# A change to a kernel

A Trainium2 kernel in Tile. Each change is traced through the code before it is run; then its result is given, and at the end why.

## The inputs

From the reference program:

~~~python
D_MODEL = 1024
BATCH = 1
SEQ = 512
DEPTH = 1
SSM_GROUP = 16
SSM_WIDTH = D_MODEL // 2
SSM_GROUPS = SSM_WIDTH // SSM_GROUP
SSM_STATE = 64
CONV_WIDTH = D_MODEL
CONV_K = 3
D_FF = 4 * D_MODEL
NORM_EPS = 1e-6
DT_MIN = 1e-3
DT_MAX = 1e-1
SPLIT_SIZES = (SSM_WIDTH, CONV_WIDTH, CONV_WIDTH, CONV_WIDTH, D_MODEL, D_MODEL)
IN_COLS = sum(SPLIT_SIZES)
SPLIT_POINTS = tuple(int(v) for v in np.cumsum(SPLIT_SIZES)[:-1])
CTX_LEN = 256
GRID_W = 64
MIX_W = D_MODEL
F_W = MIX_W // 2
F_GROUPS = 4
F_GROUP_W = F_W // F_GROUPS
DN_W = MIX_W - F_W
DN_HEADS = 4
DK = DN_W // DN_HEADS
DV = DN_W // DN_HEADS
QK_W = DN_HEADS * DK
V_W = DN_HEADS * DV
CONV_CH = 2 * QK_W + V_W
W_IN = F_W + CONV_CH + V_W + 4 * DN_HEADS
CHUNK = 64
N_GROUPS = 4
EXPERTS_PER_GROUP = 8
N_EXPERTS = N_GROUPS * EXPERTS_PER_GROUP
TOP_K = 2
D_EXPERT = D_MODEL // 2
MOE_BLOCK = 128
EPS = 1e-6
_drawn_inputs = setup_inputs
def setup_inputs(seed=0):
    out = dict(first_inputs(seed))
    for name, value in second_inputs(seed + 1).items():
        if name != "x":
            out[name + "_2"] = value
    return out
def setup_inputs(seed=0):
    import zlib
    import numpy as np
    out = dict(_drawn_inputs(seed))
    spreads = {}
    factors = {'lam_re': 64.0,
     'lam_im': 30.208,
     'log_dt': 28.752,
     'ssm_b_re': 39.779,
     'ssm_b_im': 31.544,
     'ssm_c_re': 38.712,
     'ssm_c_im': 40.552,
     'conv_b': 4.546,
     'norm_mlp_g': 2.725,
     'ctx_2': 5.347,
     'c_ctx_2': 8.0,
     'b_mod_2': 4.131,
     'norm1_g_2': 7.313,
     'onorm_g_2': 8.0,
     'norm2_g_2': 4.418,
     'b_group_2': 8.0,
     'b_router_2': 25.938,
     'final_g_2': 8.456}
    for name, (base, spread) in spreads.items():
        noise = np.random.default_rng([zlib.crc32(name.encode()), seed]).standard_normal(out[name].shape)
        drawn = base * np.exp(spread * noise) if base else spread * noise
        out[name] = __import__('jax').numpy.asarray(drawn.astype(out[name].dtype))
    for name, factor in factors.items():
        out[name] = (out[name] * factor).astype(out[name].dtype)
    return out
~~~

## The kernel

This version passes the check below. Parts that the changes do not touch are left out, as marked.

~~~python
import math
import numpy as np
from contextlib import ExitStack
from functools import partial
import concourse.bass as bass
from concourse import mybir
F32 = mybir.dt.float32
F32R = mybir.dt.float32r
BF16 = mybir.dt.bfloat16
I32 = mybir.dt.int32
AF = mybir.ActivationFunctionType
ALU = mybir.AluOpType
PSUM = bass.MemoryType.PSUM
P = 128
D = 1024
T = 512
KD = D // P
MAGIC = 1.5 * 2.0 ** 23
FILL = 1
NW = 15
NA = 5
# ... lines 22 to 27 left out
def consts_np():
    f32 = np.float32
    p = np.arange(P)
    q = p % 64
    j64 = np.arange(64)
    j32 = np.arange(32)
    parts = {}
    parts["ident"] = np.eye(P)
    same = (p[:, None] // 64) == (p[None, :] // 64)
    parts["triF"] = same & (p[:, None] <= p[None, :])
    parts["triB"] = same & (p[:, None] >= p[None, :])
    parts["same"] = same
    parts["triS"] = p[:, None] < p[None, :]
    parts["mS0"] = j64[None, :] < q[:, None]
    parts["mS1"] = j64[None, :] > q[:, None]
    parts["mI0"] = j64[None, :] >= q[:, None]
    parts["mI1"] = j64[None, :] <= q[:, None]
    odd = (p // 32) % 2
    parts["qm"] = np.stack([odd - 1.0, -1.0 * odd, 1.0 - odd, odd], 1)
    parts["pm"] = np.stack([(p // 16) % 2 == 0, (p // 16) % 2 == 1], 1)
# ... lines 48 to 53 stand in the diff
        cols += v.shape[1]
    out["c_pack"] = np.concatenate([v.astype(f32) for v in parts.values()], 1)
    def cs(num, den):
        a = 2 * np.pi * ((num % den).astype(np.float64)) / den
        return np.cos(a).astype(f32), np.sin(a).astype(f32)
    c, s = cs(p[:, None] * p[None, :], P)
    out["c_dft1"] = np.concatenate([c, s], 1)
    t = np.arange(256)
    d2 = np.zeros((P, 2, 2, 2, 256), f32)
    for par in range(2):
        c, s = cs(t[:, None] * (2 * t[None, :] + par), T)
        for tau in range(2):
            d2[:, tau, par, 0] = c[tau * P:(tau + 1) * P]
            d2[:, tau, par, 1] = -s[tau * P:(tau + 1) * P]
    out["c_dft2"] = d2.reshape(P, 2048)
    return out, off
CONSTS, COFF = consts_np()
class Kern:
    def __init__(self, tc, es, ins):
        self.tc, self.nc, self.es, self.ins = tc, tc.nc, es, ins
# ... lines 74 to 79 stand in the diff
    def pool(self, name, bufs=1, space=None, es=None, **kw):
        es = es or self.es
        if space is None:
            return es.enter_context(self.tc.tile_pool(name=name, bufs=bufs, **kw))
        return es.enter_context(self.tc.tile_pool(name=name, bufs=bufs, space=space, **kw))
# ... lines 85 to 115 left out
    def dense(self, w, aH, aL, consume, c0, ncols, r0=0, kt=8, fill=0, begun=()):
        m = 0
        for c in range(c0, c0 + ncols, 256):
            for H, L, *b in begun[m:] or self.weights(w, r0, kt, c, 256):
                ps = b[0] if b else self.pp.tile([P, T], F32, tag="acc", bufs=3, name=self.nm("acc"))
# ... lines 121 to 124 left out
    def split(self, src, H, L):
        self.nc.scalar.copy(H, src)
        self.nc.vector.tensor_sub(L, src, f(H))
    def rsqrt(self, out, v, w, q, scale, eps):
        V = self.nc.vector
        V.tensor_scalar(w, v, scale * 64 / 9, eps * 64 / 9, op0=ALU.mult, op1=ALU.add)
        V.tensor_scalar(out.bitcast(I32), w.bitcast(I32), -0.5, 1597463007.0, op0=ALU.mult, op1=ALU.add)
# ... lines 132 to 134 left out
        V.scalar_tensor_tensor(out, q, 5.0, out, op0=ALU.add, op1=ALU.mult)
        V.tensor_mul(q, out, out)
        V.scalar_tensor_tensor(q, q, -4.5 / 64, w, op0=ALU.mult, op1=ALU.mult)
        V.scalar_tensor_tensor(out, q, 1.5, out, op0=ALU.add, op1=ALU.mult)
# ... lines 139 to 142 left out
    def spread(self, ps, r, nt):
        nc = self.nc
        pt = self.pp.tile([P, T], F32, tag="tp", bufs=1, name=self.nm("tp"))
        nc.tensor.transpose(pt[:nt, :P], r, self.ident)
        rt = self.cp.tile([4, P], F32, tag="rt", bufs=2, name=self.nm("rt"))
        nc.vector.tensor_copy(rt[:nt], pt[:nt, :P])
        for t in range(nt):
            nc.tensor.matmul(ps[:, t * P:(t + 1) * P], self.ident[:nt, t:t + 1].broadcast_to([nt, P]), rt[:nt],
                             start=True, stop=True, skip_group_check=True)
    def small4(self, n=4):
        return [self.cp.tile([P, n], F32, tag=f"sm{n}{i}", bufs=2, name=self.nm("sm")) for i in range(3)]
    def exp_small(self, pool, out, x, shape, tag):
# ... lines 155 to 158 left out
        ki = pool.tile(shape, I32, tag=tag + "i", name=self.nm("ei"))
# ... lines 160 to 195 left out
    def vectors(self):
        nc, ins = self.nc, self.ins
        tes = ExitStack()
        tp = self.pool("setup", es=tes)
# ... lines 200 to 224 left out
        pt = self.pp.tile([P, T], F32, tag="tp", bufs=1, name=self.nm("tp"))
# ... lines 226 to 230 left out
        pt = self.pp.tile([P, T], F32, tag="tp", bufs=1, name=self.nm("tp"))
# ... lines 232 to 240 left out
            pt = self.pp.tile([P, T], F32, tag="acc", bufs=3, name=self.nm("acc"))
# ... lines 242 to 262 left out
    def s5_prep(self, kp, sp):
# ... lines 264 to 268 left out
        ldt, dt, mag, th, k, r, x2, s4, c4, tmp = (t(n) for n in
            ("ldt", "dt", "mag", "th", "kk", "rr", "x2", "s4", "c4", "tmp"))
        for g2 in range(2):
            src = ins["log_dt"][0].rearrange("(j g) -> g j", g=2)[g2:g2 + 1, :]
            nc.sync.dma_start(ldt[64 * g2:64 * g2 + 64, :], src.to_broadcast([64, 16]))
        V = nc.vector
# ... lines 275 to 279 left out
        V.tensor_scalar(k, k, MAGIC, None, op0=ALU.subtract)
# ... lines 281 to 287 left out
        V.tensor_scalar(q, r, 0.25, None, op0=ALU.mult)
# ... lines 289 to 293 left out
        V.scalar_tensor_tensor(s4, s4, 1.0, q, op0=ALU.add, op1=ALU.mult)
# ... lines 295 to 299 left out
        V.tensor_scalar(c4, c4, 1.0, None, op0=ALU.add)
# ... lines 301 to 330 left out
        V.tensor_tensor(fa, abB, f(ph).unsqueeze(2).broadcast_to(FS), op=ALU.mult)
        V.tensor_scalar(fb, fa, MAGIC, MAGIC, op0=ALU.add, op1=ALU.subtract)
        V.tensor_sub(fa, fa, fb)
        V.tensor_tensor(fb, abB, pl.unsqueeze(2).broadcast_to(FS), op=ALU.mult)
# ... lines 335 to 371 left out
    def s5(self, sp, u, zH, zL):
        nc = self.nc
        V, G = nc.vector, nc.gpsimd
        S = [P, T]
        def t(tag, bufs=1):
            return sp.tile(S, F32, tag=tag, bufs=bufs, name=self.nm(tag))
        st = {}
        for j in range(16):
# ... lines 380 to 405 left out
            zr, zi = m2, m4
# ... lines 407 to 433 left out
    def block1(self):
        nc, ins = self.nc, self.ins
        V, A = nc.vector, nc.scalar
        B = [P, KD, T]
# ... lines 438 to 463 left out
        cH = ap_.tile(B, F32R, tag="D", name="cH")
# ... lines 465 to 493 left out
        yb = a2.tile(B, F32, tag="F", name="yb")
        def take_yb(m, ps):
            A.copy(yb[:, m], ps)
        self.dense(ins["w_conv_out"][0], cH, cL, take_yb, 0, D, fill=1)
        def take_gc(m, ps):
            s = cv.tile([P, T], F32, tag="cg", bufs=3, name=self.nm("sg"))
            A.activation(s, ps, AF.Sigmoid, bias=b_in[:, 36 + m:37 + m])
            V.tensor_mul(yb[:, m], yb[:, m], s)
        self.dense(w_in, xH, xL, take_gc, 4608, D)
# ... lines 503 to 505 left out
        lp = tp = self.pool("late", es=aes)
        ya = lp.tile(B, F32, tag="G", name="ya")
        st = {}
        def take_gb(m, ps):
            s = tp.tile([P, T], F32, tag="sg", bufs=2, name=self.nm("sg"))
            A.activation(s, ps, AF.Sigmoid)
            st[m] = s
        self.fillers.append(self.mod((0, 1)))
# ... lines 514 to 518 left out
        mH = ap_.tile(B, F32R, tag="D", name="mH")
        mL = ap_.tile(B, F32R, tag="E", name="mL")
        def take_gs(m, ps):
            s = tp.tile([P, T], F32, tag="sg", bufs=2, name=self.nm("sg"))
            A.activation(s, ps, AF.Sigmoid, bias=b_in[:, 28 + m:29 + m])
            V.tensor_mul(s, s, ya[:, m])
            V.tensor_add(s, s, yb[:, m])
            self.split(s, mH[:, m], mL[:, m])
        self.dense(w_in, xH, xL, take_gs, 3584, D, fill=1)
# ... lines 528 to 531 left out
        self.hT = hT = hp.tile(B, F32, tag="hT", name="hT")
        self.sqa = hp.tile([P, T], F32, tag="sq", bufs=3, name="sqa")
        self.sqb = hp.tile([P, T], F32, tag="sq", bufs=3, name="sqb")
        self.to_cols(self.load_rows(ins["x"][0], "Z", a2), lambda k, pt: A.copy(hT[:, k], pt))
# ... lines 536 to 539 left out
        def take_h(m, ps):
            V.tensor_add(hT[:, m], ps, hT[:, m])
            A.activation(gH[:, m], hT[:, m], AF.Copy, scale=g[:, m:m + 1])
            V.scalar_tensor_tensor(gL[:, m], hT[:, m], g[:, m:m + 1], f(gH[:, m]), op0=ALU.mult, op1=ALU.subtract)
            if m == 0:
                A.activation(sq, hT[:, m], AF.Square)
            else:
                s = tp.tile([P, T], F32, tag="sg", bufs=2, name=self.nm("sg"))
                A.activation(s, hT[:, m], AF.Square)
                V.tensor_add(sq, sq, s)
        self.dense(ins["w_out"][0], mH, mL, take_h, 0, D)
# ... lines 551 to 556 stand in the diff
        gF = self.v["norm_final_g"]
        for gi in range(4):
            fH = ap_.tile(B, F32R, tag="D", name=self.nm("fH"))
            fL = ap_.tile(B, F32R, tag="E", name=self.nm("fL"))
            def take_f(m, ps):
                r = tp.tile([P, T], F32, tag="sg", bufs=2, name=self.nm("sg"))
# ... lines 563 to 565 left out
            self.dense(ins["w_ff1"][0], gH, gL, take_f, gi * D, D, fill=FILL)
            if gi == 0:
                ps = self.pp.tile([P, T], F32, tag="acc", bufs=3, name=self.nm("acc"))
                nc.tensor.matmul(ps, self.ones, sq, start=True, stop=True)
                w = tp.tile([P, T], F32, tag="sg", bufs=2, name=self.nm("sg"))
                V.tensor_scalar(w, ps, 1.0 / D, 1e-6, op0=ALU.mult, op1=ALU.add)
                V.reciprocal(v2, w)
            def take_o(m, ps):
                s = tp.tile([P, T], F32, tag="sg", bufs=2, name=self.nm("sg"))
                V.tensor_mul(s, ps, v2)
                V.tensor_add(hT[:, m], hT[:, m], s)
                if gi == 3:
                    for dst, sc in ((self.sqa, 1.0), (self.sqb, gF[:, m:m + 1])):
                        if m == 0:
                            A.activation(dst, hT[:, m], AF.Square, scale=sc)
                        else:
                            s = tp.tile([P, T], F32, tag="sg", bufs=2, name=self.nm("sg"))
                            A.activation(s, hT[:, m], AF.Square, scale=sc)
                            V.tensor_add(dst, dst, s)
            self.dense(ins["w_ff2"][0], fH, fL, take_o, 0, D, r0=gi * D, fill=FILL)
# ... lines 586 to 588 left out
    def bview(self, a, shape):
        return a.broadcast_to(shape)
    def setup2(self, tp):
        nc, ins = self.nc, self.ins
        cp = self.cp
        vr = tp.tile([P, P], F32, name="vr2")
# ... lines 595 to 605 left out
        gw = tp.tile([P, 8, 16], F32, name="gw")
# ... lines 607 to 612 left out
        al = tp.tile([P, 8], F32, name="al")
        nc.sync.dma_start(self.dtb, ins["dt_bias_2"].rearrange("l a h -> l (a h)").to_broadcast([P, 8]))
        nc.sync.dma_start(al, ins["a_log_2"].rearrange("l a h -> l (a h)").to_broadcast([P, 8]))
        self.exp_small(tp, self.ea, al, [P, 8], "ea")
# ... lines 617 to 621 left out
    def mod(self, ns):
        nc, ins = self.nc, self.ins
        with ExitStack() as es:
# ... lines 625 to 629 left out
            pt = self.pp.tile([P, T], F32, tag="tp", bufs=1, name=self.nm("tp"))
# ... lines 631 to 656 left out
                pt = self.pp.tile([P, T], F32, tag="tp", bufs=1, name=self.nm("tp"))
# ... lines 658 to 666 left out
        V, A = nc.vector, nc.scalar
# ... lines 668 to 670 left out
            ps = self.pp.tile([P, T], F32, tag="acc", bufs=3, name=self.nm("acc"))
# ... lines 672 to 674 left out
        pt = self.pp.tile([P, T], F32, tag="tp", bufs=1, name=self.nm("tp"))
# ... lines 676 to 678 left out
        def t_(n):
            return dp.tile(S, F32, tag=n, name=self.nm(n))
# ... lines 681 to 687 left out
        V.scalar_tensor_tensor(g, gx, 0.0, e, op0=ALU.max, op1=ALU.add)
        V.tensor_tensor(g, g, self.ea.unsqueeze(1).broadcast_to(S), op=ALU.mult)
        V.tensor_scalar(g, g, -1.0, None, op0=ALU.mult)
        return beta, g
    def delta(self, dp, nt, kT, k_tok, v_tok, beta, g, qT, Sb, fresh, E, oT):
        nc = self.nc
        V, A, M = nc.vector, nc.scalar, nc.tensor
        n = nt * P
        HT = 4 * nt
# ... lines 697 to 699 left out
        def t_(tag, shape, dt=F32, bufs=1):
            return dp.tile(shape, dt, tag=tag, bufs=bufs, name=self.nm(tag))
# ... lines 702 to 715 left out
        V.tensor_tensor(egl, gl_ps, gc, op=ALU.subtract)
# ... lines 717 to 720 left out
        pt = self.pp.tile([P, T], F32, tag="tp", bufs=1, name=self.nm("tp"))
# ... lines 722 to 760 left out
        def pairs(aT, bT, out, mask, scale):
# ... lines 762 to 773 left out
            for d in range(2):
                o = out[:, d]
                if scale is not None:
                    o4 = o.rearrange("p (h t) j -> p h t j", t=nt)
                    s4 = scale[:, :, 4 * d:4 * d + 4].rearrange("p t h -> p h t").unsqueeze(3)
# ... lines 779 to 784 left out
        NI = 2 * HT
# ... lines 786 to 813 left out
        D = {0: x1[:, :HT], 1: x2[:, HT:NI]}
# ... lines 815 to 822 left out
        for step in range(2):
            res = [q_("cp") for _ in range(nb2)]
            for i in range(NI):
                d, a = divmod(i, HT)
                for par in range(2):
                    src = slice(64 * par + 32 * (1 - d), 64 * par + 32 * (1 - d) + 32)
# ... lines 829 to 851 left out
        for d in range(2):
            u4 = U[:, d].rearrange("p (h t) j -> p h t j", t=nt)
            def sc(a):
# ... lines 855 to 890 left out
        for r in range(nch):
            fc = {0: r, 1: nch - 1 - r}
            es = esr[:, r]
            vn = self.pp.tile([P, T], F32, tag="tp", bufs=1, name=self.nm("vn"))
# ... lines 895 to 931 left out
            if qT is not None:
                po = q_("o")
                at = [divmod(fc[d], 2) for d in range(2)]
# ... lines 935 to 957 left out
        ps = self.pp.tile([P, T], F32, tag="tp", bufs=1, name=self.nm("tp"))
# ... lines 959 to 966 left out
        pt = self.pp.tile([P, T], F32, tag="tp", bufs=1, name=self.nm("tp"))
# ... lines 968 to 970 left out
    def tok(self, src, dst, nt, h):
        nc = self.nc
        pt = self.pp.tile([P, T], F32, tag="tp", bufs=1, name=self.nm("tp"))
# ... lines 974 to 978 left out
        V, A = nc.vector, nc.scalar
# ... lines 980 to 1003 left out
            pt = self.pp.tile([P, T], F32, tag="tp", bufs=1, name=self.nm("tp"))
# ... lines 1005 to 1020 left out
            ps = self.pp.tile([P, T], F32, tag="acc", bufs=3, name=self.nm("acc"))
# ... lines 1022 to 1046 left out
    def x_path(self):
        nc, ins = self.nc, self.ins
        V, A, M, Q = nc.vector, nc.scalar, nc.tensor, nc.gpsimd
        B = [P, KD, T]
        nt = 4
        hT, hp = self.hT, self.hp
# ... lines 1053 to 1062 left out
            return self.pp.tile([P, T], F32, tag="acc", bufs=3, name=self.nm("acc"))
# ... lines 1064 to 1077 left out
        r1, e_ = (self.cp.tile([P, 4], F32, name=n) for n in ("r1", "s1"))
# ... lines 1079 to 1081 left out
        first = [(*hl, acc_()) for hl in self.weights(w, 0, 8, 1024, 256)]
# ... lines 1083 to 1135 left out
            pt = self.pp.tile([P, T], F32, tag="tp", bufs=1, name=self.nm("tp"))
# ... lines 1137 to 1148 left out
        E = hp.tile([P, 8, T], F32, tag="hT", name="E")
        late, Sb = {}, [self.S0]
        def oT_():
            late["o"] = dp.tile([P, 4, T], F32, tag="qT", name="oT")
            Sb.append(dp.tile([P, 8, P], F32, tag="pad0", name="S1"))
# ... lines 1154 to 1232 left out
        on = self.v["onorm_g_2"]
# ... lines 1234 to 1260 left out
        self.acc = rp.tile([P, 4, D], F32, name="x3")
        self.ew = [self.pool("ewa", reuse_waits="tile")]
# ... lines 1263 to 1266 left out
        ps = self.pp.tile([P, T], F32, tag="tp", bufs=1, name=self.nm("tp"))
# ... lines 1268 to 1270 left out
        V.tensor_tensor(self.wr, self.wr, G2.unsqueeze(2).broadcast_to([P, 8, 36]), op=ALU.mult)
# ... lines 1272 to 1293 left out
        self.rsqrt(r, ps[:, :4], w_, q_, 1.0 / D, 1e-6)
        self.rows = [rp.tile([P, D], F32, tag=f"rows{t}", name=f"rows{t}") for t in range(4)]
        self.wes.close()
        self.route(lt_ps, r)
    def route(self, lt_ps, r2):
        nc, ins = self.nc, self.ins
        V, A, M = nc.vector, nc.scalar, nc.tensor
        rp = self.rp
        self.xmd = self.dr.tile([T + 1, D], F32, name="xmd")
        es = ExitStack()
        self.ew.append(self.pool("ewb", reuse_waits="tile"))
        self.lp = lp = self.pool("lists")
        self.rank = lp.tile([P, 4, 32], F32, name="rank")
        self.vals = vals = lp.tile([P, 4, 16, 6], F32R, name="vals")
        self.toks = lp.tile([P, 4, 2], F32R, name="toks")
        self.extra = lp.tile([1, 33], I32, name="extra")
        self.both = lp.tile([1, 16], I32, name="both")
# ... lines 1311 to 1317 left out
        lg_ps = self.pp.tile([P, T], F32, tag="tp", bufs=1, name="lg")
        for t in range(4):
            M.transpose(lg_ps[:, 36 * t:36 * t + 36], lt[:, t * P:(t + 1) * P], self.ident[:36, :36])
        for t in range(4):
            A.activation(self.rows[t], self.acc[:, t], AF.Copy, scale=r2[:, t:t + 1])
            nc.scalar.dma_start(self.xmd[t * P:(t + 1) * P, :], self.rows[t])
        zr = xp.tile([1, D], F32, name="zr")
        nc.gpsimd.memset(zr, 0.0)
        nc.scalar.dma_start(self.xmd[T:T + 1, :], zr)
        cnt = [0]
        def t_(*shape, dt=F32):
            cnt[0] += 1
            return xp.tile([P, *shape], dt, name=f"rt{cnt[0]}")
        L = t_(4, 36)
        V.tensor_tensor(L, lg_ps[:, :144].rearrange("p (t c) -> p t c", c=36),
                        r2.unsqueeze(2).broadcast_to([P, 4, 36]), op=ALU.mult)
        V.tensor_tensor(L, L, self.br.unsqueeze(1).broadcast_to([P, 4, 36]), op=ALU.add)
        X = mybir.AxisListType.X
        iota = self.c["iota"]
        def bc(a, n):
            return a.unsqueeze(2).broadcast_to([P, 4, n])
        def first_max(a, n):
            m, q, pm, oh = t_(4), t_(4, n), t_(4), t_(4, n)
            V.tensor_reduce(m, a, axis=X, op=ALU.max)
            V.tensor_tensor(q, a, bc(m, n), op=ALU.is_equal)
            V.scalar_tensor_tensor(q, q, -100.0, iota[:, :n].unsqueeze(1).broadcast_to([P, 4, n]),
                                   op0=ALU.mult, op1=ALU.add)
            V.tensor_reduce(pm, q, axis=X, op=ALU.min)
            V.tensor_tensor(oh, q, bc(pm, n), op=ALU.is_equal)
            return m, oh
        def softmax(a, m, n):
            e, s = t_(4, n), t_(4)
            V.tensor_tensor(e, a, bc(m, n), op=ALU.subtract)
            A.activation(e, e, AF.Exp)
            V.tensor_reduce(s, e, axis=X, op=ALU.add)
            V.reciprocal(s, s)
            V.tensor_tensor(e, e, bc(s, n), op=ALU.mult)
            return e
        def pick(e, oh, n):
            q, s = t_(4, n), t_(4)
            V.tensor_mul(q, e, oh)
            V.tensor_reduce(s, q, axis=X, op=ALU.add)
# ... lines 1360 to 1364 left out
        ogB = og.unsqueeze(3).broadcast_to(S4)
        V.tensor_tensor(el, L[:, :, 4:].rearrange("p t (g e) -> p t g e", g=4), ogB, op=ALU.mult)
        V.tensor_reduce(elg, el.rearrange("p t g e -> p t e g"), axis=X, op=ALU.add)
# ... lines 1368 to 1370 left out
        _, o2 = first_max(e2, 8)
        oh12, mk = t_(4, 8), t_(4, 32, dt=BF16)
        def spread(a, b):
            V.tensor_tensor(a.rearrange("p t (g e) -> p t g e", g=4), ogB, b.unsqueeze(2).broadcast_to(S4), op=ALU.mult)
# ... lines 1375 to 1381 stand in the diff
            M.matmul(rk[:, 32 * (4 - n):128], one, mk[:, :n], start=False, stop=(n == 1), skip_group_check=True)
        for t in range(4):
            M.matmul(rk[0:1, 128:160], one[:, 0:1], mk[:, t], start=(t == 0), stop=(t == 3), skip_group_check=True)
        V.scalar_tensor_tensor(self.rank, rk[:, :128].rearrange("p (t e) -> p t e", e=32), 1.0, mk,
# ... lines 1386 to 1389 left out
        V.tensor_scalar(ov, ov, MAGIC, MAGIC, op0=ALU.add, op1=ALU.subtract)
        V.tensor_scalar(ov, ov, 0.0, None, op0=ALU.max)
        V.tensor_copy(self.extra[:, :32], ov)
        V.tensor_reduce(q, ov, axis=X, op=ALU.max)
# ... lines 1394 to 1398 left out
        p1, p2 = pick(pe, o1, 8), pick(pe, o2, 8)
# ... lines 1400 to 1406 left out
        V.tensor_tensor(w12, o1, bc(p1, 8), op=ALU.mult)
        V.tensor_tensor(e2, o2, bc(p2, 8), op=ALU.mult)
        V.tensor_add(w12, w12, e2)
# ... lines 1410 to 1415 stand in the diff
                V.tensor_copy(hi, w4[:, :, a, c])
                V.tensor_sub(v4[:, :, a, :, 3 + 2 * c], w4[:, :, a, c], f(hi))
        es.close()
    def moe(self, out):
        nc, ins, tc = self.nc, self.ins, self.tc
        V, A, M = nc.vector, nc.scalar, nc.tensor
# ... lines 1422 to 1424 left out
        acc = self.acc
        wg, wu, wd = (ins[f"w_{n}_2"][0] for n in ("gate", "up", "down"))
        iota = self.c["iota"]
        r1 = self.rp.tile([P, 4, 512], F32, tag="h3a", name="moe1")
# ... lines 1429 to 1448 stand in the diff
                                  w[e, k0 * P:(k0 + n) * P].rearrange("(k p) c -> p k c", p=P))
                ts.append(tl.rearrange("p (k c) -> p k c", k=n))
            return ts
        def onehot(p):
            oh = t_("oh", [P, 4, P], F32R, 2, self.lp)
            V.tensor_tensor(oh.rearrange("p t (e s) -> p t e s", e=2),
                            iota[:, :64].unsqueeze(1).unsqueeze(1).broadcast_to([P, 4, 2, 64]),
                            ranks(p).unsqueeze(3).broadcast_to([P, 4, 2, 64]),
                            op=ALU.is_equal)
            return oh
        def per_slot(oh, v):
            pw = p_("cb", 3)
            for t in range(4):
                M.matmul(pw[:, :v.shape[-1]], oh[:, t], v[:, t], start=(t == 0), stop=(t == 3))
            return pw
        def gather(out_, idx):
            nc.gpsimd.indirect_dma_start(
                out=out_, out_offset=None, in_=self.xmd,
                in_offset=bass.IndirectOffsetOnAxis(ap=idx, axis=0))
        def index(pw, tag):
            idx = t_("idx" + tag, [P, 1], I32, 2, self.lp)
# ... lines 1470 to 1485 stand in the diff
                for k in range(4):
                    kk = 4 * hf + k
                    M.transpose(ps[:, k * P:(k + 1) * P], xt[:, kk * P:(kk + 1) * P], self.ident)
                for k in range(4):
                    kk = 4 * hf + k
                    A.activation(xs[:, kk], ps[:, k * P:(k + 1) * P], AF.Identity, scale=self.G2[:, kk:kk + 1],
                                 bias=self.sh2[:, kk:kk + 1])
        def gate_up(ws, xs, s0, tag="gu", bufs=1, between=(), start=4):
            gu = p_(tag, bufs)
            between = list(between)
            for k in range(8):
                if k >= start:
                    for fn in between[:3 if k < 6 else 1 if k == 6 else 0]:
                        fn()
                        between.remove(fn)
                for j in range(2):
                    M.matmul(gu[64 * j:64 * j + 64], xs[:, k, s0:s0 + 64], ws[2 * (k // 4) + j][:, k % 4],
                             start=(k == 0), stop=(k == 7), tile_position=(0, 64 * j), skip_group_check=True)
            A.activation(sg, gu[64:], AF.Silu)
            V.tensor_mul(hid, gu[:64], sg)
            for fn in between:
                fn()
        def hidden(first=V.tensor_copy):
            pt = p_("tr", 1)
            for q in range(4):
                M.transpose(pt[:, q * 64:(q + 1) * 64], hid[:, q * P:(q + 1) * P], self.ident[:64, :64])
            hT = t_("hT", [P, 4, 64])
# ... lines 1513 to 1531 stand in the diff
            def part(j, t):
                cs = slice(512 * j, 512 * j + 512)
                ps = p_("cb", 3)
                for n, (oT, yy) in enumerate(es):
                    M.matmul(ps, oT[:, t * P:(t + 1) * P], yy[:, cs], start=(n == 0), stop=(n == len(es) - 1))
                V.tensor_add(acc[:, t, cs], acc[:, t, cs], ps)
            return [partial(part, j, t) for j in range(2) for t in range(4) if es]
        def places(rank, o, n, tag):
            oh = t_("oh" + tag, [P, 4, P], F32R)
            ne = rank.shape[2]
            rk = t_("rk" + tag, [P, 4, ne])
            V.tensor_scalar(rk, rank, -float(o), None, op0=ALU.add)
            S_ = [P, 4, ne, n]
            for r in range(0, P, ne * n):
                V.tensor_tensor(oh[:, :, r:r + ne * n].rearrange("p t (e s) -> p t e s", e=ne),
                                iota[:, :n].unsqueeze(1).unsqueeze(1).broadcast_to(S_),
                                rk.unsqueeze(3).broadcast_to(S_), op=ALU.is_equal)
            return oh
        def ranks(p):
            return self.rank[:, :, expert(2 * p):expert(2 * p) + 9:8]
        xb1 = r1[:, 3].rearrange("p (k s) -> p k s", k=8)
# ... lines 1553 to 1557 left out
        def normed(ps, xb):
            S_ = [P, 8, 64]
            V.tensor_tensor(xb, ps.rearrange("p (k s) -> p k s", k=8), self.G2.unsqueeze(2).broadcast_to(S_), op=ALU.mult)
            V.tensor_tensor(xb, xb, self.sh2.unsqueeze(2).broadcast_to(S_), op=ALU.add)
            return xb
        def block_up(ws, xb, h):
            gu = p_("dn", 1)
            for k in range(8):
                for o in range(4):
                    j, c = divmod(o, 2)
                    M.matmul(gu[32 * o:32 * o + 32, :256], xb[:, k, 32 * h:32 * h + 32],
                             ws[2 * (k // 4) + j][:, k % 4, 256 * c:256 * c + 256],
                             start=(k == 0), stop=(k == 7), tile_position=(0, 32 * o), skip_group_check=True)
            sb, hb = (t_(n, [P, 256])[:64] for n in ("sb", "hb"))
# ... lines 1572 to 1578 stand in the diff
            hT = t_("hTb", [P, 4, 32])
            V.tensor_copy(hT.rearrange("p (c h) s -> p h c s", h=2), pt[:, :P].rearrange("p (h c s) -> p h c s", h=2, c=2))
            dn = p_("dn", 1)
            for q in range(4):
                for o in range(4):
                    M.matmul(dn[32 * o:32 * o + 32, :256], hT[:, q], ws[4 + q // 2][:, q % 2, 256 * o:256 * o + 256],
# ... lines 1585 to 1590 stand in the diff
                A.copy(yyb[32 * h:32 * h + 32, cs], yb[a])
                V.tensor_sub(yyb[64 + 32 * h:96 + 32 * h, cs], yb[a], f(yH[a]))
        def more(p, pw):
            idx, w = index(pw, "1"), listed(pw, 32, "1")
            at = t_("at", [P, 1], bufs=3)
            V.tensor_scalar(at, pw[:, 0:1], float(T), None, op0=ALU.add)
            nx = nc.values_load(self.both[0:1, p:p + 1], min_val=0, max_val=28,
# ... lines 1598 to 1604 stand in the diff
            V.tensor_copy(idx, w[:64, :, 0])
            return idx, w
        def rows2(far, h):
            gather(xt1[64:], far[0][:, h:h + 1])
        def vals(p):
            return self.vals[:, :, p]
        def wide_up(ws):
            gate_up(ws, normed(prepare(64), t_("xb2", [P, 8, 64])), 0, "cb", 3)
        def wide_down(ws, w):
            for fn in combined([down(ws, hidden(), w[:, 1:2], w[:, 0:1], yx, "b")]):
                fn()
# ... lines 1616 to 1627 stand in the diff
                            ies.enter_context(tc.If(nx > 1 + 2 * b))
                            far = further(per_slot(places(ranks(i // 2), 96 + 64 * b, 64, "b"), vals(i // 2)))
                            rows2(far, i % 2)
# ... lines 1631 to 1637 stand in the diff
        with tc.high_priority():
            ohs = [onehot(p) for p in range(2)]
            pw = per_slot(ohs[0], self.toks)
# ... lines 1641 to 1647 stand in the diff
        for o in range(4):
            nc.scalar.dma_start(m5b[32 * o:32 * o + 32], self.mod5[:, 256 * o:256 * o + 256].to_broadcast([32, 256]))
        yyb, yx = t_("yyb", [P, D], F32R), t_("rows3", [P, D], F32R, pool=self.rp)
        for j in range(2):
            V.tensor_scalar(yyb[:, 512 * j:512 * j + 512], iota, 0.0, None, op0=ALU.mult)
            A.activation(xt1[:, 512 * j:512 * j + 512], iota, AF.Copy, scale=0.0)
        columns()
        oh1, oh2 = places(ranks(0), 64, 32, "b"), places(ranks(0), 96, 64, "2")
        firsts, far = [], None
        def ahead():
            nonlocal far
# ... lines 1659 to 1665 stand in the diff
            if h == 0 and p < 14:
                oh = onehot(p + 2)
            ws = load(i)
            if i:
                with tc.If(length(i, engines=[mybir.EngineType.Pool]) > 1):
                    rows2(far, h)
            if h and p < 15:
# ... lines 1673 to 1686 stand in the diff
            else:
                if p < 15:
                    columns()
                if p < 14:
                    pw = per_slot(oh, vals(p + 2))
            hT = hidden(V.tensor_copy if h else A.copy)
            if p < 15:
                if h == 0:
# ... lines 1695 to 1701 stand in the diff
                wv.append(fetch(pw))
            elif i == 29:
                nc.scalar.dma_start(xt, ins["final_g_2"].rearrange("(a d) -> a d", a=1).to_broadcast([P, D]))
            if pw1:
                firsts.append(more(p + 1, pw1))
            now = far
            if pw2:
# ... lines 1709 to 1719 stand in the diff
            for i in range(32):
                nx = length(i)
                with tc.If(nx > last):
                    ws = load(i)
                    rc = t_("rc", [P, 4, 2])
                    V.tensor_scalar(rc, ranks(i // 2), -32.0 * last, None, op0=ALU.add)
                    with tc.For_i(last, nx, 2):
                        V.tensor_scalar(rc, rc, -64.0, None, op0=ALU.add)
                        far = further(per_slot(places(rc, 0, 64, "b"), vals(i // 2)))
                        rows2(far, i % 2)
                        wide_up(ws)
# ... lines 1731 to 1737 stand in the diff
                cs = slice(512 * j, 512 * j + 512)
                parts[4 * j + t]()
                A.activation(sq[:, cs], acc[:, t, cs], AF.Square, accum_out=s2[:, t, j:j + 1])
            if t % 2:
                ss, r, w, q = (mp.tile([P, 2], F32, name=f"f{n}{t}") for n in "srwq")
                V.tensor_add(ss, s2[:, t - 1:t + 1, 0], s2[:, t - 1:t + 1, 1])
                self.rsqrt(r, ss, w, q, 1.0 / D, 1e-6)
                rr[t - 1], rr[t] = r[:, 0:1], r[:, 1:2]
        for t in range(4):
            a = acc[:, t]
# ... lines 1748 to 1751 left out
                V.scalar_tensor_tensor(a, a, rr[t], fg, op0=ALU.mult, op1=ALU.mult)
            (nc.sync, nc.scalar)[t % 2].dma_start(out[t * P:(t + 1) * P, :], a)
    def run(self, out):
        self.ppes = ExitStack()
# ... lines 1756 to 1761 stand in the diff
        self.ppes.close()
        self.moe(out)
_INS = ["x", "norm_mix_g", "w_in", "b_in", "lam_re", "lam_im", "log_dt", "ssm_b_re", "ssm_b_im", "ssm_c_re",
        "ssm_c_im", "ssm_d", "w_glu_a", "w_glu_b", "conv_w", "conv_b", "w_conv_out", "w_out", "norm_mlp_g", "w_ff1",
# ... lines 1766 to 1768 left out
_OUT = (1, T, D)
# ... lines 1770 to 1772 left out
def kernel(**inputs):
# ... lines 1774 to 1778 left out
    data = {n: np.ascontiguousarray(inputs[n]) for n in _INS}
    data.update(CONSTS)
    for name, a in data.items():
        arrays[f"in_{name}_dram"] = a
        ins[name] = nc.dram_tensor(f"in_{name}_dram", a.shape, mybir.dt.from_np(a.dtype), kind="ExternalInput").ap()
# ... lines 1784 to 1788 left out
~~~

## The check

Each version is built for the chip and then run in the instruction-level simulator with its race detector on. The run must end, and the outputs must be finite and agree with the reference within bounds. A version can fail by a data race, a semaphore race, a deadlock, NaN or inf, wrong values, a read of memory that it has not written, or a refusal by the build. The simulator fills memory that was never written with NaN and refuses most reads of bytes that still belong to an earlier tile. Tile gives a tile its slot at its first write; tiles of one tag take their slots in the order in which the code first writes them, while other ready work may be reordered; a deadlock over slots is found when the kernel is built.

## Change 1, to the kernel above

~~~diff
--- before.py
+++ after.py
@@ -48,6 +48,7 @@
     parts["ab"] = np.tile(np.concatenate([np.arange(32) * 16, np.arange(16)]), (P, 1))
     parts["iota"] = np.tile(np.arange(T), (P, 1))
     parts["tok"] = np.stack([p + P * t - T for t in range(4)], 1)
+    parts["sc"] = np.stack([4 * T + p // 64, 2 * (p % 64), 8 * T + p // 32, 4 * (p % 32)], 1)
     out, off, cols = {}, {}, 0
     for k, v in parts.items():
         off[k] = (cols, v.shape[1])
@@ -74,6 +75,7 @@
         self.n = 0
         self.fillers = []
         self.chunk = 0
+        self.turn = 1
     def nm(self, s):
         self.n += 1
         return f"{s}_{self.n}"
@@ -551,6 +553,10 @@
         aes.close()
         fes = ExitStack()
         tp = self.pool("ff", es=fes)
+        zr = tp.tile([P, D], F32, name="zr")
+        nc.gpsimd.memset(zr, 0.0)
+        for t in range(0, 2 * T, P):
+            nc.scalar.dma_start(self.yd[t:t + P], zr)
         v2 = tp.tile([P, T], F32, name="v2")
         xp = self.pool("ctxk", es=fes)
         self.fillers.append(self.ctx_path(xp))
@@ -1375,7 +1381,7 @@
         V.tensor_add(oh12, o1, o2)
         spread(mk, oh12)
         V.tensor_copy(self.toks, self.c["tok"].unsqueeze(2).broadcast_to([P, 4, 2]))
-        V.tensor_copy(vals[:, :, :, 0:2], self.c["tok"].unsqueeze(2).unsqueeze(3).broadcast_to([P, 4, 16, 2]))
+        V.tensor_copy(vals[:, :, :, 0], self.c["tok"].unsqueeze(2).broadcast_to([P, 4, 16]))
         rk = self.pp.tile([P, T], F32, tag="q", bufs=4, name="rk")
         M.matmul(rk[:, :128], tri, mk, start=True, stop=False, skip_group_check=True)
         for n in (3, 2, 1):
@@ -1410,6 +1416,13 @@
         spread(wt, w12)
         w4 = wt.rearrange("p t (a c b) -> p t a c b", a=2, c=2)
         v4 = vals.rearrange("p t (b a) v -> p t a b v", a=2)
+        s2, tk, d2 = t_(4, 32), t_(4), t_(4, 2, 8)
+        spread(s2, o2)
+        s4 = s2.rearrange("p t (a c b) -> p t a c b", a=2, c=2)
+        V.tensor_scalar(tk, self.c["tok"], -float(T), None, op0=ALU.add)
+        V.tensor_tensor(d2, s4[:, :, :, 0], s4[:, :, :, 1], op=ALU.add)
+        for a in range(2):
+            V.scalar_tensor_tensor(v4[:, :, a, :, 1], d2[:, :, a], float(T), bc(tk, 8), op0=ALU.mult, op1=ALU.add)
         for a in range(2):
             for c in range(2):
                 hi = v4[:, :, a, :, 2 + 2 * c]
@@ -1429,20 +1442,22 @@
         yr = self.rp.tile([P, 2, D], F32R, tag="h3b", name="moey")
         xt, xs, xt1 = (self.rp.tile([P, D], F32, tag=f"rows{t}", name=f"moe2{t}") for t in range(3))
         xs = xs.rearrange("p (k s) -> p k s", k=8)
-        m5, y, sg, hid = r1[:, 0], r1[:, 1], r1[64:, 2], r1[:64, 2]
+        m5, sg, hid = r1[:, 0], r1[64:, 2], r1[:64, 2]
         def t_(tag, shape, dt=F32, bufs=1, pool=mp):
             return pool.tile(shape, dt, tag=tag, bufs=bufs, name=self.nm(tag))
         def p_(tag, bufs):
             return pp.tile([P, 512], F32, tag=tag, bufs=bufs, name=self.nm(tag))
         def expert(i):
             return i % 4 * 8 + i // 4
+        def chunk(name, dt=F32):
+            c = self.chunk % NW
+            self.chunk += 1
+            return self.ew[c >= NA].tile([P, 2048], dt, tag=f"ew{c}", name=self.nm(name))
         def load(i):
             e = expert(i)
             ts = []
             for w, k0, n in ((wu, 0, 4), (wg, 0, 4), (wu, 4, 4), (wg, 4, 4), (wd, 0, 2), (wd, 2, 2)):
-                c = self.chunk % NW
-                self.chunk += 1
-                tl = self.ew[c >= NA].tile([P, 2048], F32, tag=f"ew{c}", name=self.nm("ew"))
+                tl = chunk("ew")
                 if UNGATED < self.chunk <= NW:
                     A.copy(tl[0:1, 0:1], go)
                 nc.sync.dma_start(tl.rearrange("p (k c) -> p k c", k=n),
@@ -1470,16 +1485,30 @@
             V.tensor_scalar(idx, pw[:, 0:1], float(T), None, op0=ALU.add)
             return idx
         def listed(pw, n, tag):
-            w = t_("wv" + tag, [P, 2, 2], F32, 4)
-            V.tensor_scalar(w[:, :, 0], pw[:, 0:1].broadcast_to([P, 2]), float(T), None, op0=ALU.add)
+            w = t_("wv" + tag, [P, 2, 3], F32, 4)
+            V.tensor_scalar(w[:, :, 0:3:2], pw[:, 0:2].unsqueeze(1).broadcast_to([P, 2, 2]), float(T), None, op0=ALU.add)
             V.tensor_reduce(w[:, :, 1], pw[:, 2:6].rearrange("p (e v) -> p e v", e=2), axis=X, op=ALU.add)
             for b in range(0, P, 2 * n):
                 V.tensor_copy(w[b + n:b + 2 * n, 0], w[b:b + n, 0])
                 V.tensor_copy(w[b:b + n, 1], w[b + n:b + 2 * n, 1])
             return w
+        def targets(w, n, tag):
+            m = P // n
+            base, own = (self.c["sc"][:, m - 2 + i:m - 1 + i] for i in range(2))
+            q, a = (t_(x + tag, [P, 2]) for x in ("tq", "ta"))
+            sx = t_("sx" + tag, [P, 2], I32, 4)
+            V.scalar_tensor_tensor(q, w[:, :, 2], float(T), own.broadcast_to([P, 2]), op0=ALU.is_equal, op1=ALU.mult)
+            V.tensor_scalar(a, w[:, :, 2], -float(T), float(m), op0=ALU.add, op1=ALU.mult)
+            V.scalar_tensor_tensor(sx, a, base, q, op0=ALU.add, op1=ALU.add)
+            return sx
+        def scatter(sx, src, m):
+            nc.gpsimd.indirect_dma_start(
+                out=self.yd.rearrange("r (m c) -> (r m) c", m=m),
+                out_offset=bass.IndirectOffsetOnAxis(ap=sx, axis=0), in_=src, in_offset=None)
         def fetch(pw):
             gather(xt, index(pw, ""))
-            return listed(pw, 64, "")
+            w = listed(pw, 64, "")
+            return w, targets(w, 64, "")
         def columns():
             for hf in range(2):
                 ps = p_("xt", 2)
@@ -1513,19 +1542,24 @@
             for q, put in ((0, first), (2, V.tensor_copy)):
                 put(hT[:, q:q + 2], pt[:, 64 * q:64 * q + 128].rearrange("p (k s) -> p k s", k=2))
             return hT
-        def down(ws, hT, wsl, idf, yy, tag=""):
+        def outputs(ws, hT, wsl):
             dn = p_("dn", 1)
             for q in range(4):
                 for j in range(2):
                     M.matmul(dn[64 * j:64 * j + 64], hT[:, q], ws[4 + q // 2][:, q % 2, 512 * j:512 * j + 512],
                              start=(q == 0), stop=(q == 3), tile_position=(0, 64 * j), skip_group_check=True)
+            self.turn = 4 - self.turn
+            y = r1[:, self.turn]
             V.scalar_tensor_tensor(y, dn, wsl, m5, op0=ALU.mult, op1=ALU.mult)
+            return y
+        def down(ws, hT, wsl, idf, yy, tag=""):
+            y = outputs(ws, hT, wsl)
             for j in range(2):
                 cs = slice(512 * j, 512 * j + 512)
                 a, b = slice(64 * j, 64 * j + 64), slice(64 - 64 * j, P - 64 * j)
                 A.copy(yy[a, cs], y[a])
                 V.tensor_sub(yy[b, cs], y[a], f(yy[a, cs]))
-            oT = t_("oh" + tag if tag else "oT", [P, T], F32R, 1 if tag else 2)
+            oT = t_("oh" + tag, [P, T], F32R) if tag else places_of[len(pair)]
             V.tensor_scalar(oT, iota, idf, None, op0=ALU.is_equal)
             return oT, yy
         def combined(es):
@@ -1572,7 +1606,7 @@
             A.activation(sb, gu[64:, :256], AF.Silu)
             V.tensor_mul(hb, gu[:64, :256], sb)
             return hb
-        def block_down(ws, w, hb, h):
+        def block_down(ws, w, hb, h, sx):
             pt = p_("tr", 1)
             for c in range(2):
                 M.transpose(pt[:, c * 64:c * 64 + 64], hb[:, c * P:c * P + P], self.ident[:64, :64])
@@ -1585,6 +1619,9 @@
                              start=(q == 0), stop=(q == 3), tile_position=(0, 32 * o), skip_group_check=True)
             yb, yH = t_("sb", [P, 256]), t_("hb", [P, 256], F32R)
             V.scalar_tensor_tensor(yb, dn[:, :256], w[:, 1:2], m5b, op0=ALU.mult, op1=ALU.mult)
+            if sx is not None:
+                scatter(sx, yb, 4)
+                return
             A.copy(yH, yb)
             for o in range(4):
                 cs, a = slice(256 * o, 256 * o + 256), slice(32 * o, 32 * o + 32)
@@ -1598,7 +1635,7 @@
                                 engines=[mybir.EngineType.Pool])
             with tc.If(nx > 0):
                 gather(xt1[:64], idx[:64])
-            return w, at
+            return w, at, targets(w, 32, "1") if p < 15 else None
         def further(pw):
             w = listed(pw, 64, "2")
             idx = t_("idx2", [64, 2], I32, 2, self.lp)
@@ -1616,12 +1653,15 @@
         def length(i, **kw):
             e = expert(i)
             return nc.values_load(self.extra[0:1, e:e + 1], min_val=0, max_val=14, **kw)
-        def longer(i, ws, nx, w, xb, far):
+        def longer(i, ws, nx, first, xb, far):
+            w, sx = first[0], first[2]
+            if sx is not None:
+                sx = sx[:, i % 2:i % 2 + 1]
             with tc.If(nx > 0):
                 with tc.If(nx > 1) as more_:
                     hb = block_up(ws, xb, i % 2)
                     wide_up(ws)
-                    block_down(ws, w[:, i % 2], hb, i % 2)
+                    block_down(ws, w[:, i % 2], hb, i % 2, sx)
                     wide_down(ws, far[1][:, i % 2])
                     with ExitStack() as ies:
                         for b in range(1, INLINE):
@@ -1631,7 +1671,7 @@
                             wide_up(ws)
                             wide_down(ws, far[1][:, i % 2])
                 with more_.Else():
-                    block_down(ws, w[:, i % 2], block_up(ws, xb, i % 2), i % 2)
+                    block_down(ws, w[:, i % 2], block_up(ws, xb, i % 2), i % 2, sx)
         engs = [mybir.EngineType.PE, mybir.EngineType.DVE, mybir.EngineType.Activation, mybir.EngineType.Pool]
         mes = ExitStack()
         mes.enter_context(tc.manual_schedule(engines={mybir.EngineType.PE}))
@@ -1641,7 +1681,8 @@
             gather(xt, index(pw, ""))
             go = t_("go", [1, 1])
             A.copy(go, xt[0:1, 0:1])
-        wv = [listed(per_slot(ohs[0], vals(0)), 64, "")]
+        w0 = listed(per_slot(ohs[0], vals(0)), 64, "")
+        wv = [(w0, targets(w0, 64, ""))]
         nc.scalar.dma_start(m5[:64], self.mod5[:, :512].to_broadcast([64, 512]))
         nc.scalar.dma_start(m5[64:], self.mod5[:, 512:].to_broadcast([64, 512]))
         m5b = t_("m5b", [P, 256])
@@ -1659,7 +1700,7 @@
             wv.append(fetch(per_slot(ohs[1], vals(1))))
             firsts.append(more(0, per_slot(oh1, vals(0))))
             far = further(per_slot(oh2, vals(0)))
-        pair, prev = [], []
+        pair = []
         nx = length(0, engines=engs)
         for i in range(32):
             p, h = divmod(i, 2)
@@ -1673,14 +1714,13 @@
                 oh2 = places(ranks(p + 1), 96, 64, "2")
             if h == 0 and 0 < p < 15:
                 oh1 = places(ranks(p + 1), 64, 32, "b")
-            gate_up(ws, xs, 64 * h, between=combined(pair if i == 31 else prev) if i else [ahead],
+            gate_up(ws, xs, 64 * h, between=combined(pair) if i == 31 else [] if i else [ahead],
                     start=4 if i else 1)
             if i == 0:
                 with tc.If(length(0, engines=[mybir.EngineType.Pool]) > 1):
                     rows2(far, 0)
                 oh1 = places(ranks(1), 64, 32, "b")
             nx0, nx = nx, length(i + 1, engines=engs) if i < 31 else None
-            prev = []
             pw = pw1 = pw2 = None
             if h == 0:
                 ps = prepare(0)
@@ -1695,7 +1735,11 @@
                     pw1 = per_slot(oh1, vals(p + 1))
                 else:
                     pw2 = per_slot(oh2, vals(p + 1))
-            pair.append(down(ws, hT, wv[p][:, h, 1:2], wv[p][:, h, 0:1], yr[:, h]))
+            w, sx = wv[p]
+            if p < 15:
+                scatter(sx[:, h:h + 1], outputs(ws, hT, w[:, h, 1:2]), 2)
+            else:
+                pair.append(down(ws, hT, w[:, h, 1:2], w[:, h, 0:1], yr[:, h]))
             if h == 0:
                 xb = normed(ps, xb1)
             if pw:
@@ -1709,11 +1753,19 @@
                 far = further(pw2)
             if i == 31:
                 most = nc.values_load(self.extra[0:1, 32:33], min_val=0, max_val=14)
-            longer(i, ws, nx0, firsts[p][0], xb, now)
-            if h:
-                ob = t_("ob", [P, T], F32R)
+            longer(i, ws, nx0, firsts[p], xb, now)
+            if i == 29:
+                for t in range(4):
+                    tl = chunk("yd").rearrange("p (c d) -> p c d", c=2)
+                    nc.sync.dma_start(tl, self.yd[:2 * T].rearrange("(c t p) d -> t p c d", c=2, p=P)[t])
+                    for j in range(2):
+                        V.tensor_add(acc[:, t], acc[:, t], tl[:, j])
+                tl = chunk("oT", F32R)
+                places_of = [tl[:, 512 * j:512 * j + 512] for j in range(3)]
+            if i == 31:
+                ob = places_of[2]
                 V.tensor_scalar(ob, iota, firsts[p][1], None, op0=ALU.is_equal)
-                prev, pair = pair + [(ob, yyb)], []
+                pair.append((ob, yyb))
         mes.close()
         last = 1 + 2 * INLINE
         with tc.If(most > last):
@@ -1731,7 +1783,7 @@
                         wide_down(ws, far[1][:, i % 2])
         fg, sq = xt, xs.rearrange("p k s -> p (k s)")
         s2 = mp.tile([P, 4, 2], F32, name="s2")
-        parts = combined(prev[1:])
+        parts = combined(pair[1:])
         rr = [None] * 4
         for t in range(4):
             for j in range(2):
@@ -1756,6 +1808,7 @@
         self.es.enter_context(self.ppes)
         self.dr = self.pool("dram", space=bass.MemoryType.DRAM)
         self.mod5 = self.dr.tile([1, D], F32, name="mod5")
+        self.yd = self.dr.tile([2 * T + 64, D], F32, name="yd")
         self.setup()
         self.block1()
         self.x_path()
~~~

### Trace

1. Hunks in diff order.
   - Constant `sc`: [P,4].
   - `self.turn = 1`.
   - block1 zeroes `yd` rows 0..1023 from `zr`, a [P,D] tile in pool "ff".
   - route: `vals` column 0 keeps the token, and column 1 becomes a target from `s2`, `tk`, `d2`.
   - moe: `y` is dropped from the r1 views, and `chunk()` is factored out of `load`.
   - `listed` widens to [P,2,3]; `targets`, `scatter` and the `fetch` result are new.
   - `outputs` is split from `down` and alternates `r1[:, self.turn]`; untagged `oT` becomes `places_of[len(pair)]`.
   - `block_down` may scatter; `more` returns a third item; `longer` passes `sx`.
   - The main loop scatters for p<15 and keeps `pair` for p=15.
   - At i=29 four `yd` chunks are added to `acc`, and a fifth chunk becomes `places_of`.
   - After the tail: `combined(pair[1:])`.
   - run: `yd` is a DRAM tile [1088,1024].

2. Are the target rows right? For token n, `tk` = n-512-512 = n-1024. Column 1 is n-1024+512s, with s=1 for the second choice. `listed` adds 512, giving n-512+512s. `targets` with m=2: a = (n-1024+512s)*2, plus base 2048+p//64, gives 2(n+512s)+half. The largest is 2*1023+1 = 2047. An empty slot sums to 0, so w=512, a=0, q=2*(p%64), and the index is 2048..2175, the last row of the [2176,512] view. With m=4 the base is 4096+p//32: real rows reach 4095 and empty ones 4096..4223, of 4352. All are in bounds, and indices within one DMA are unique, as the Trainium skill's DMA page requires of a scatter.

3. Can one token fill two slots of a pair? `expert(2p)` and `expert(2p)+8` lie in neighbouring groups, while `spread` multiplies by `ogB`, one group per token. Thus only one of the pair applies, and `d2` is 0 or 1. The v4 order (b a) matches p = 2b+a: i=2p gives group 0 or 2 by p%2, and within-group index p//2. The integers of column 1 are at most 1024 in magnitude, against 512 in column 0. The index arithmetic closes.

4. Are `w` and the halves aligned? `w[:, :, 0:3:2]` takes `pw[:, 0:2]` broadcast over e, so item 0 is the gather index and item 2 the target. The partition copies carry all three items. For n=32 the blocks b=0 and b=64 match the repeated layout of `places(...,64,32)`, which `range(0, P, 64)` writes twice. Every element of `vals` is written: 0, 1, and 2..5 by the hi/lo loop.

5. Is `yd` ordered? It is a Tile DRAM tile. The zero DMAs, every scatter (whose `out` is the whole view) and the four reads at i=29 are accesses of that tile, and Tile tracks RAW, WAR and WAW. The scatters of i=29's `longer` are traced before the reads, and p=15 never scatters (`sx` is None in its `longer`, and the main loop tests `p < 15`). Rows 0..1023 are written before being read, and the dump rows are not read.

6. Does alternating `y` hurt `xb1 = r1[:, 3]`? The first call gives 4-1=3 and the second 1. At i=0, y sits on r1[:,3], then `normed(ps, xb1)` rewrites it after the scatter has read it, so that trip is sound. `xb` must live until `longer` at i=1. Calls per trip in the trace are one main plus one `wide_down` plus INLINE-1 more. With INLINE even, odd trips start on 1 and the main write spares `xb`; an even trip's second `wide_down` lands on 3 and spoils `xb` only when that branch runs. With INLINE odd, the main call of each odd trip overwrites `xb` before `block_up` reads it. INLINE's value is left out, so this remains a possible wrong-values fault rather than a settled one.

7. Which slots do the chunks take? `load` takes six. After `load(29)` the counter is 30*6=180, and 180%15=0. The `yd` chunks take ew0..ew3 (180..183); the `oT` chunk is 184, slot ew4, in `self.ew[0]` as 4<NA. `load(30)` takes 185..190, ew5..ew10. `load(31)` takes 191..196, ew11..ew14, ew0, ew1. ew0 and ew1 are released once the adds into `acc` end, and these need nothing later than trip 31. The main loop therefore gets its slots.

8. Who reads the `oT` chunk last? `places_of` is three views of chunk 184. Trip 30 writes view 0 (`len(pair)`=0), trip 31 view 1, and `ob` is view 2. `combined(pair)` at i=31 reads view 0. Views 1 and 2 are read only by `parts = combined(pair[1:])`, whose `parts[4 * j + t]()` matmuls are traced after the whole `with tc.If(most > last):` block.

9. What does that block allocate? It runs `for i in range(32)` in Python, with `ws = load(i)` in every trip, so 192 chunks are traced whatever `most` is at run time. The counter enters at 197: 197%15=2, then 198→ew3, 199→ew4. So the third chunk of the tail's i=0 asks for ew4 again. The pools show one buffer: `self.pool("ewa", reuse_waits="tile")` with the default bufs=1, and `chunk` passes no other count.

10. Can the ew4 slot be free by then? A Tile release depends on all accessors of the tile. Tile 184 has accessors after the `If`: the `parts` matmuls on `oT[:, t * P:(t + 1) * P]`. Its release therefore comes after them. Those matmuls add into `acc[:, t, cs]`, which the tail's `wide_down` also updates through `combined`, so they follow the tail. The tail's `wide_up(ws)` needs the load whose slot awaits the release. Tail load waits on release of 184, that waits on the final matmuls, and these wait on the tail: a cycle.

11. Might reordering undo it? The contents of a Tile `If` are scheduled as one unit, so the later matmuls cannot be interleaved into it; the `acc` dependency holds them behind it as well. `reuse_waits="tile"` gives no second buffer. The old code held `oT` under tag "oT" with two buffers and `ob` under its own tag in `mp`, apart from the ew tags, so the tail's loads never asked for those slots. Moving the views to ew4 introduces the dependence.

12. Remaining new operands. `scatter` is issued from GpSimd, as the Trainium skill's DMA page requires for indirect DMA, and reads SBUF. `targets` and `listed` run on VectorE, and only `pw` is in PSUM, one tensor input. These places close.

13. Ranking: the ew4 cycle does not depend on data, because the tail is traced unconditionally, and slot cycles are met when the kernel is built. The `xb1` overlap depends on an unprinted constant and on the counts, and would show only in a run. The forecast is a slot deadlock at the build, with wrong values as the lesser alternative.

Verdict before the run: it deadlocks (chance of passing: 12 in 100).

### Result

The version deadlocked.

~~~text
DeadlockException: Deadlock detected!
Tile ew_3787_24257 (needed by I-24237, BassTileConditionalBlock from kernel.py::1771) is waiting for a slot of tag 'ew4' of pool 'ewa' (bufs=1); all of that tag's slots are held by oT_3653_23392.
If the tiles on a line above must be live at the same time, raise bufs= for their tag or give some of them another tag.
  line 1838, in kernel: with tile.TileContext(nc) as tc:
~~~

## Trying a fix

Steps 8 to 10 found it: oT_3653_23392 is the chunk behind `places_of`, holding ew4 (bufs=1); ew_3787_24257 is the tail's load. The last matmuls must precede the tail's `If`. Step 6's `xb1` overlap is mended too: only even main trips may use `r1[:, 3]`.

~~~diff
--- before.py
+++ after.py
@@ -76,5 +76,4 @@
         self.fillers = []
         self.chunk = 0
-        self.turn = 1
     def nm(self, s):
         self.n += 1
@@ -1543,5 +1542,5 @@
                 put(hT[:, q:q + 2], pt[:, 64 * q:64 * q + 128].rearrange("p (k s) -> p k s", k=2))
             return hT
-        def outputs(ws, hT, wsl):
+        def outputs(ws, hT, wsl, row=1):
             dn = p_("dn", 1)
             for q in range(4):
@@ -1549,6 +1548,5 @@
                     M.matmul(dn[64 * j:64 * j + 64], hT[:, q], ws[4 + q // 2][:, q % 2, 512 * j:512 * j + 512],
                              start=(q == 0), stop=(q == 3), tile_position=(0, 64 * j), skip_group_check=True)
-            self.turn = 4 - self.turn
-            y = r1[:, self.turn]
+            y = r1[:, row]
             V.scalar_tensor_tensor(y, dn, wsl, m5, op0=ALU.mult, op1=ALU.mult)
             return y
@@ -1738,5 +1736,5 @@
             w, sx = wv[p]
             if p < 15:
-                scatter(sx[:, h:h + 1], outputs(ws, hT, w[:, h, 1:2]), 2)
+                scatter(sx[:, h:h + 1], outputs(ws, hT, w[:, h, 1:2], 3 - 2 * h), 2)
             else:
                 pair.append(down(ws, hT, w[:, h, 1:2], w[:, h, 0:1], yr[:, h]))
@@ -1769,4 +1767,6 @@
         mes.close()
         last = 1 + 2 * INLINE
+        for fn in combined(pair[1:]):
+            fn()
         with tc.If(most > last):
             for i in range(32):
@@ -1784,10 +1784,8 @@
         fg, sq = xt, xs.rearrange("p k s -> p (k s)")
         s2 = mp.tile([P, 4, 2], F32, name="s2")
-        parts = combined(pair[1:])
         rr = [None] * 4
         for t in range(4):
             for j in range(2):
                 cs = slice(512 * j, 512 * j + 512)
-                parts[4 * j + t]()
                 A.activation(sq[:, cs], acc[:, t, cs], AF.Square, accum_out=s2[:, t, j:j + 1])
             if t % 2:
~~~

All accessors of the ew4 chunk now precede the tail, so its release no longer depends on the block that asks for the slot. The sums into `acc` keep every term. Even main trips write `r1[:, 3]` before `xb` is formed, and every other call uses `r1[:, 1]`. No tile is added. What remains is a race around the scatters that the deadlock hid. Chance of passing: 79 in 100.

The patched version passed the check.

The pass confirms that the slot cycle is gone; the `xb1` edit was not tested alone, and the patched version was not run on a chip. The patch cures the fault, but gives up interleaving the last adds with the Squares. "must precede" is too strong: a slot of a tag that the tail never asks for would also break the cycle. "Even main trips write `r1[:, 3]`" fails at trip 30, and "only" fails since `xb` is dead after an odd trip's `block_up`.

## Why change 1 failed

The rule comes from the message and the code: a one-slot tag cannot serve a conditional block while the slot's holder has readers placed behind that block. Before the change `oT` and `ob` could be read after the tail, because no load in it asked for their tags. Moving the readers ahead of the block removes the cycle, and the views can stay in the chunk.

On a chip. The build stops while the instructions are being ordered, so no program exists and nothing reaches a chip.

The trace in hindsight. The forecast was right. Steps 7 to 10 decided it, and their counts of 180, 184 and 197 hold. Step 10 is false in "Those matmuls add into `acc[:, t, cs]`": they write a PSUM tile from `p_("cb", 3)`, and `V.tensor_add` updates `acc`. Step 11's "the `acc` dependency holds them behind it as well" is therefore false of the matmuls; the "cb" tag's first-write order and the block's unity put them behind the tail. Step 6 rested on the left-out INLINE. The patched version drops the `self.turn` alternation, so its pass does not show whether the overlap on `xb1` would have given wrong values.

To carry over. When a change borrows a slot from a rotating one-slot tag for a tile read after a later conditional block, count the tag's turns through that block, including the loads it traces whatever the run-time condition is.
